# Regrouping the token blocks to 256/384/384, moving the first expert gather one group earlier, and carrying the gate-spread buffers into the dense phase

A Trainium2 kernel in Tile, reviewed for correctness before it was run.

## The reference

~~~python
import math
import jax
import jax.numpy as jnp
from jax import lax
import numpy as np
D_MODEL = 1024
BATCH = 1
SEQ = 1024
DEPTH = 1
D_MIX = D_MODEL
CONV_CH = D_MIX // 2
CONV_GROUPS = 8
CONV_K = 3
N_HEADS = 8
N_KV_HEADS = 2
HEAD_DIM = 64
ATTN_WIDTH = N_HEADS * HEAD_DIM
KV_WIDTH = N_KV_HEADS * HEAD_DIM
IN_WIDTH = 3 * CONV_CH + ATTN_WIDTH + 2 * KV_WIDTH
WINDOW = 128
BLOCK = 128
N_BUCKETS = 32
MAX_DISTANCE = 128
PEER_HEADS = 8
PEER_NKEYS = 128
PEER_EXPERTS = PEER_NKEYS * PEER_NKEYS
PEER_DK = 128
PEER_TOPK = 16
PEER_CHUNK = 128
EPS = 1e-6
kernel_name = 'hymba_conv_swa_peer_adaln_block'
def rms_norm(x, g):
    xf = x.astype(jnp.float32)
    y = xf * lax.rsqrt(jnp.mean(xf * xf, axis=-1, keepdims=True) + EPS)
    return (y * g.astype(jnp.float32)).astype(x.dtype)
def group_rms_norm(y, g, n_groups):
    w = y.shape[-1]
    yg = y.reshape(y.shape[:-1] + (n_groups, w // n_groups))
    return rms_norm(yg, g.reshape(n_groups, w // n_groups)).reshape(y.shape)
def t5_bucket(dist):
    max_exact = N_BUCKETS // 2
    d = jnp.maximum(dist, 1).astype(jnp.float32)
    large = max_exact + (jnp.log(d / max_exact) / math.log(MAX_DISTANCE / max_exact)
                         * (N_BUCKETS - max_exact)).astype(jnp.int32)
    large = jnp.minimum(large, N_BUCKETS - 1)
    return jnp.where(dist < max_exact, dist, large)
def short_conv(b_gate, c_gate, h, conv_w):
    u = c_gate * h
    s = u.shape[1]
    up = jnp.pad(u, ((0, 0), (CONV_K - 1, 0), (0, 0)))
    y = conv_w[0] * up[:, 0:s]
    for j in range(1, CONV_K):
        y = y + conv_w[j] * up[:, j:j + s]
    return b_gate * y
def window_attention(q, k, v, rel_bias, sinks):
    bsz, s = q.shape[0], q.shape[1]
    nb = s // BLOCK
    grp = N_HEADS // N_KV_HEADS
    qb = q.reshape(bsz, nb, BLOCK, N_KV_HEADS, grp, HEAD_DIM)
    kb = k.reshape(bsz, nb, BLOCK, N_KV_HEADS, HEAD_DIM)
    vb = v.reshape(bsz, nb, BLOCK, N_KV_HEADS, HEAD_DIM)
    def with_prev(t):
        prev = jnp.concatenate([jnp.zeros_like(t[:, :1]), t[:, :-1]], axis=1)
        return jnp.concatenate([prev, t], axis=2)
    kw = with_prev(kb)
    vw = with_prev(vb)
    scores = jnp.einsum('bnqkgd,bnjkd->bnkgqj', qb, kw).astype(jnp.float32) * (HEAD_DIM ** -0.5)
    qi = jnp.arange(BLOCK)[:, None]
    kj = jnp.arange(2 * BLOCK)[None, :]
    dist = qi + BLOCK - kj
    bias = rel_bias.astype(jnp.float32)[t5_bucket(jnp.maximum(dist, 0))]
    bias = bias.transpose(2, 0, 1).reshape(N_KV_HEADS, grp, BLOCK, 2 * BLOCK)
    blk = jnp.arange(nb)[:, None, None]
    valid = (dist >= 0) & (dist < WINDOW) & (blk * BLOCK - BLOCK + kj >= 0)
    scores = jnp.where(valid[None, :, None, None], scores + bias, -jnp.inf)
    sink = sinks.astype(jnp.float32).reshape(N_KV_HEADS, grp)[None, None, :, :, None]
    m = jnp.maximum(scores.max(axis=-1), sink)
    p = jnp.exp(scores - m[..., None])
    denom = p.sum(axis=-1) + jnp.exp(sink - m)
    o = jnp.einsum('bnkgqj,bnjkd->bnkgqd', p, vw.astype(jnp.float32)) / denom[..., None]
    o = o.transpose(0, 1, 4, 2, 3, 5).reshape(bsz, s, ATTN_WIDTH)
    return o.astype(q.dtype)
def peer_ffn(h, wq, keys, u_tab, v_tab):
    bsz, s, d = h.shape
    def chunk(ht):
        t = ht.shape[0]
        q = (ht @ wq).reshape(t, PEER_HEADS, 2, PEER_DK)
        sa = jnp.einsum('thd,hnd->thn', q[:, :, 0], keys[0]).astype(jnp.float32)
        sb = jnp.einsum('thd,hnd->thn', q[:, :, 1], keys[1]).astype(jnp.float32)
        va, ia = lax.top_k(sa, PEER_TOPK)
        vb, ib = lax.top_k(sb, PEER_TOPK)
        cand = (va[..., :, None] + vb[..., None, :]).reshape(t, PEER_HEADS, PEER_TOPK * PEER_TOPK)
        cidx = (ia[..., :, None] * PEER_NKEYS + ib[..., None, :]).reshape(t, PEER_HEADS, PEER_TOPK * PEER_TOPK)
        top, pos = lax.top_k(cand, PEER_TOPK)
        eidx = jnp.take_along_axis(cidx, pos, axis=-1)
        g = jax.nn.softmax(top, axis=-1).astype(ht.dtype)
        u = u_tab[eidx]
        v = v_tab[eidx]
        a = jax.nn.gelu(jnp.einsum('thkd,td->thk', u, ht))
        return jnp.einsum('thk,thkd->td', g * a, v)
    out = lax.map(chunk, h.reshape(-1, PEER_CHUNK, d))
    return out.reshape(bsz, s, d)
def setup_inputs(seed: int = 0) -> dict:
    key = jax.random.key(seed)
    ks = jax.random.split(key, 20)
    f32 = jnp.float32
    nrm = lambda k, shp, sc: jax.random.normal(k, shp, f32) * sc
    return {
        'x': nrm(ks[0], (BATCH, SEQ, D_MODEL), 1.0),
        'c': nrm(ks[1], (BATCH, D_MODEL), 1.0),
        'w_ada': nrm(ks[2], (DEPTH, D_MODEL, 6 * D_MODEL), 0.5 * D_MODEL ** -0.5),
        'b_ada': nrm(ks[3], (DEPTH, 6 * D_MODEL), 0.02),
        'norm1_g': 1.0 + nrm(ks[4], (DEPTH, D_MODEL), 0.1),
        'w_in': nrm(ks[5], (DEPTH, D_MODEL, IN_WIDTH), D_MODEL ** -0.5),
        'conv_w': nrm(ks[6], (DEPTH, CONV_K, CONV_CH), CONV_K ** -0.5),
        'q_norm_g': 1.0 + nrm(ks[7], (DEPTH, HEAD_DIM), 0.1),
        'k_norm_g': 1.0 + nrm(ks[8], (DEPTH, HEAD_DIM), 0.1),
        'sinks': nrm(ks[9], (DEPTH, N_HEADS), 0.5),
        'rel_bias': nrm(ks[10], (N_BUCKETS, N_HEADS), 0.5),
        'conv_out_g': 1.0 + nrm(ks[11], (DEPTH, CONV_CH), 0.1),
        'attn_out_g': 1.0 + nrm(ks[12], (DEPTH, ATTN_WIDTH), 0.1),
        'w_out': nrm(ks[13], (DEPTH, D_MIX, D_MODEL), D_MIX ** -0.5),
        'norm2_g': 1.0 + nrm(ks[14], (DEPTH, D_MODEL), 0.1),
        'peer_wq': nrm(ks[15], (DEPTH, D_MODEL, PEER_HEADS * 2 * PEER_DK), D_MODEL ** -0.5),
        'peer_keys': nrm(ks[16], (DEPTH, 2, PEER_HEADS, PEER_NKEYS, PEER_DK), PEER_DK ** -0.5),
        'peer_u': nrm(ks[17], (DEPTH, PEER_EXPERTS, D_MODEL), D_MODEL ** -0.5),
        'peer_v': nrm(ks[18], (DEPTH, PEER_EXPERTS, D_MODEL), 0.5),
    }
def reference(x, c, w_ada, b_ada, norm1_g, w_in, conv_w, q_norm_g, k_norm_g, sinks, rel_bias,
              conv_out_g, attn_out_g, w_out, norm2_g, peer_wq, peer_keys, peer_u, peer_v):
    bsz, s, _ = x.shape
    cond = jax.nn.silu(c)
    splits = [CONV_CH, 2 * CONV_CH, 3 * CONV_CH, 3 * CONV_CH + ATTN_WIDTH,
              3 * CONV_CH + ATTN_WIDTH + KV_WIDTH]
    for l in range(DEPTH):
        mod = cond @ w_ada[l] + b_ada[l]
        sh1, sc1, g1, sh2, sc2, g2 = jnp.split(mod, 6, axis=-1)
        h = rms_norm(x, norm1_g[l]) * (1.0 + sc1[:, None]) + sh1[:, None]
        proj = h @ w_in[l]
        b_gate, c_gate, hc, q, k, v = jnp.split(proj, splits, axis=-1)
        y_conv = short_conv(b_gate, c_gate, hc, conv_w[l])
        q = rms_norm(q.reshape(bsz, s, N_HEADS, HEAD_DIM), q_norm_g[l])
        k = rms_norm(k.reshape(bsz, s, N_KV_HEADS, HEAD_DIM), k_norm_g[l])
        v = v.reshape(bsz, s, N_KV_HEADS, HEAD_DIM)
        y_attn = window_attention(q, k, v, rel_bias, sinks[l])
        mixed = jnp.concatenate([group_rms_norm(y_conv, conv_out_g[l], CONV_GROUPS),
                                 group_rms_norm(y_attn, attn_out_g[l], N_HEADS)], axis=-1)
        x = x + g1[:, None] * (mixed @ w_out[l])
        h2 = rms_norm(x, norm2_g[l]) * (1.0 + sc2[:, None]) + sh2[:, None]
        x = x + g2[:, None] * peer_ffn(h2, peer_wq[l], peer_keys[l], peer_u[l], peer_v[l])
    return x
_drawn_inputs = setup_inputs
def setup_inputs(seed=0):
    import zlib
    import numpy as np
    out = dict(_drawn_inputs(seed))
    spreads = {}
    factors = {'q_norm_g': 4.463, 'k_norm_g': 4.914, 'sinks': 64.0}
    for name, (base, spread) in spreads.items():
        noise = np.random.default_rng([zlib.crc32(name.encode()), seed]).standard_normal(out[name].shape)
        drawn = base * np.exp(spread * noise) if base else spread * noise
        out[name] = jnp.asarray(drawn.astype(out[name].dtype))
    for name, factor in factors.items():
        out[name] = (out[name] * factor).astype(out[name].dtype)
    return out
~~~

## The kernel before

This version passed the check below.

Parts that the change does not touch are left out, as marked.

~~~python
import math
from contextlib import ExitStack
import numpy as np
import concourse.bass as bass
import concourse.tile as tile
from concourse import mybir
from concourse._compat import with_exitstack
F32 = mybir.dt.float32
F32R = mybir.dt.float32r
BF16 = mybir.dt.bfloat16
I32 = mybir.dt.int32
U32 = mybir.dt.uint32
AF = mybir.ActivationFunctionType
ALU = mybir.AluOpType
AX = mybir.AxisListType
PSUM = bass.MemoryType.PSUM
DRAM = bass.MemoryType.DRAM
P = 128
D = 1024
NC = D // P
S = 1024
NH = 8
PH = 8
TOPK = 16
EPS = 1e-6
NEG = -1e30
LOWEST = -3e38
COLS = {}
# ... lines 29 to 31 left out
    COLS[_name] = (_n, _n + _w)
    _n += _w
NCOL = _n
CROWS = [(0, 16), (1, 8), (2, 8), (3, 8), (4, 4), (5, 4), (6, 4), (7, 4)] + [(a, 1) for a in range(8, 16)]
CSTART = np.concatenate([[0], np.cumsum([w for _, w in CROWS])]).tolist()
NCAND = CSTART[-1]
GROUPS = [(0, 384), (384, 384), (768, 256)]
DT0, DT = 128, 576
HN = DT // 2
GTILES = [(0, 128), (704, 64), (768, 128), (896, 128)]
GOFF = np.concatenate([[0], np.cumsum([w for _, w in GTILES])]).tolist()
GT = len(GTILES)
NG = GOFF[-1]
OUTS = {"out": (NG, D), "outT": (P, NC, DT)}
J = 4
TB = 32
HOT = "APVA"
RATEA, RATE = 1.75, 0.5
ORDER = True
BACK = 0
ADA_RATE, ADA0 = 0.3, 0.0
NW = 7
LAG = 0
STEP = 3
SPREAD = 0.94
PRE = 1
FIRST, SECOND = 8, 10
CY, ROWS, EARLY = 0, 1, 0
TM = 384
GPLAN = []
for _gi, (_, _w) in enumerate(GTILES):
    GPLAN += [("h", _gi, 0)] + [("u", _gi, k) for k in range(_w)]
    GPLAN += [("v", _gi, k) for k in range(_w)] + [("g", _gi, 0), ("x", _gi, 0)]
NA = 129
RING = 6
XB = 4
ATT = 0.0
H2U, H2A = 1, 10
GC0 = -7
QB = 4
KLAG = 0
MANUAL = None
@with_exitstack
def hymba_peer_kernel(ctx: ExitStack, tc: tile.TileContext, a, out: bass.AP, outT: bass.AP):
    nc = tc.nc
    V, A, G, PE = nc.vector, nc.scalar, nc.gpsimd, nc.tensor
    const = ctx.enter_context(tc.tile_pool(name="const", bufs=1))
    dram = ctx.enter_context(tc.tile_pool(name="dram", bufs=1, space=DRAM))
    gat = ctx.enter_context(tc.tile_pool(name="gat", bufs=1))
    cols = const.tile([P, NCOL], F32, name="cols")
    nc.sync.dma_start(cols, a["cols"])
    ident = const.tile([P, P], F32, name="ident")
    nc.sync.dma_start(ident, a["ident"])
    iota = const.tile([P, P], F32, name="iota")
    nc.sync.dma_start(iota, a["iota"])
    identr = const.tile([P, P], F32R, name="identr")
    A.copy(identr, ident)
    rank = const.tile([P, 16, 16], BF16, name="rank")
    A.copy(rank, iota[:, 0:16].unsqueeze(2).to_broadcast([P, 16, 16]))
    onesd = const.tile([P, P], F32, name="onesd")
    V.memset(onesd, 1.0 / D)
    ones = const.tile([P, P], F32, name="ones")
    V.memset(ones, 1.0)
    epsc = const.tile([P, 1], F32, name="epsc")
    V.memset(epsc, EPS)
    negsink = const.tile([P, NH], F32, name="negsink")
    mod = const.tile([P, 48], F32, name="mod")
    gs = const.tile([P, 16], F32, name="gs")
    qg8 = const.tile([P, 1], F32, name="qg8")
# ... lines 101 to 104 left out
    x2d = dram.tile([NG, D], F32, name="x2d")
    h2d = dram.tile([NG, D], F32, name="h2d")
    x2t = dram.tile([P, NC, DT], F32, name="x2t")
    g2d = dram.tile([P, D], F32, name="g2d")
    h2s = dram.tile([2, P, NC, DT], F32, name="h2s")
    gd = dram.tile([DT // TB, P, P, TB], F32, name="gd")
    biasd = dram.tile([P, NH, 384], F32, name="biasd")
    cond = const.tile([P, 8], F32, name="cond")
# ... lines 113 to 116 left out
    ba = fe.enter_context(tc.tile_pool(name="ba", bufs=4))
    bb = fe.enter_context(tc.tile_pool(name="bb", bufs=4))
    t1 = fe.enter_context(tc.tile_pool(name="t1", bufs=1))
    tp = fe.enter_context(tc.tile_pool(name="tp", bufs=2))
    wp = fe.enter_context(tc.tile_pool(name="wp", bufs=3))
    hot = ExitStack()
    lv = hot.enter_context(tc.tile_pool(name="lv", bufs=1, side="right"))
    sel = hot.enter_context(tc.tile_pool(name="sel", bufs=1, side="right"))
    gpc = tc.tile_pool(name="gp", bufs=2, space=PSUM, side="right")
    gp = gpc.__enter__()
    pj = fe.enter_context(tc.tile_pool(name="pj", bufs=2, space=PSUM))
    pm = fe.enter_context(tc.tile_pool(name="pm", bufs=3, space=PSUM))
    q0 = tp.tile([P, TM], F32, name="q", bufs=QB)
    V.memset(q0[:, 0:1], 0.0)
    kpH = t1.tile([P, P], F32R, name="kpH")
    kpL = t1.tile([P, P], F32R, name="kpL")
    vpv = t1.tile([P, P], F32, name="vpv")
    upv = t1.tile([P, 4, 2], F32, name="upv")
    V.memset(upv, 0.0)
    stat = t1.tile([P, 5, 10], F32, name="stat")
    nc.sync.dma_start(stat, a["stat"])
    back = t1.tile([10, 5, P], F32, name="back")
    nc.sync.dma_start(back, a["back"])
    done = []
    def ada(parts, ap, ring, sums=None):
        n = 0
        for i in parts:
            acc = sums if sums is not None and i == parts[0] else ap.tile([P, D], F32, name="acc", bufs=1)
            for c in range(NC):
                wt = ring[n % len(ring)]
                n += 1
                nc.sync.dma_start(wt, a["w_ada"][i, :, c, :])
                if c == 0:
                    V.tensor_scalar(acc, wt, cond[:, c:c + 1], None, op0=ALU.mult)
                else:
                    V.scalar_tensor_tensor(acc, wt, cond[:, c:c + 1], acc, op0=ALU.mult, op1=ALU.add)
                yield
            mps = pm.tile([P, 8], F32, name="pm")
            for m in range(NC):
                PE.matmul(mps[:, m:m + 1], acc[:, P * m:P * (m + 1)], ones[:, 0:1], start=True, stop=True)
            V.tensor_add(mod[:, 8 * i:8 * i + 8], mps, cols[:, COLS["b"][0] + 8 * i:COLS["b"][0] + 8 * i + 8])
            if i == 5:
                b2 = ap.tile([P, D], F32, name="b2", bufs=1)
                nc.sync.dma_start(b2, a["b_g2"])
                for h in range(2):
                    ps = pm.tile([P, 512], F32, name="pm")
                    PE.matmul(ps, ones, acc[:, 512 * h:512 * h + 512], start=True, stop=True)
                    V.tensor_add(b2[:, 512 * h:512 * h + 512], ps, b2[:, 512 * h:512 * h + 512])
                nc.sync.dma_start(g2d, b2)
            done.append(i)
            if i == 1:
                V.scalar_tensor_tensor(gs[:, 0:8], mod[:, 8:16], 1.0, colr("g1"), op0=ALU.add, op1=ALU.mult)
            if i == 4:
                V.scalar_tensor_tensor(gs[:, 8:16], mod[:, 32:40], 1.0, colr("g2"), op0=ALU.add, op1=ALU.mult)
    def bias_table(ap):
        relb = ap.tile([32, NH], F32, name="relb", bufs=1)
        nc.sync.dma_start(relb, a["rel_bias"])
        bkt = ap.tile([32, 384], F32, name="bkt", bufs=1)
        nc.sync.dma_start(bkt, a["bucket"])
        bmask = ap.tile([P, 384], F32, name="bmask", bufs=1)
        nc.sync.dma_start(bmask, a["bmask"])
        rb = ap.tile([32, NH, P], F32, name="rb", tag="acc", bufs=1)
        V.tensor_copy(rb, relb.unsqueeze(2).to_broadcast([32, NH, P]))
        for h in range(NH):
            bp = pm.tile([P, 384], F32, name="pm")
            PE.matmul(bp, rb[:, h, :], bkt, start=True, stop=True)
            bt = ap.tile([P, 384], F32, name="bt")
            V.tensor_add(bt, bp, bmask)
            nc.sync.dma_start(biasd[:, h, :], bt)
    shifted = bass.AP(tensor=biasd.tensor, offset=biasd.offset + 127,
                      ap=[[NH * 384 - 1, P], [384, NH], [1, 2 * P]])
    tasks, rest = [], []
    def bg(us):
        for t in list(tasks):
            t[2] += us * t[1]
            while t[2] >= 1.0:
# ... lines 193 to 195 left out
                if end:
                    tasks.remove(t)
                    break
    def drain(t):
        if t in tasks:
            for _ in t[0]:
                pass
            tasks.remove(t)
    def add(gen, rate, credit=0.0):
        t = [gen, rate, credit]
        tasks.append(t)
        return t
    def bigt(pool, name, dt, cnt=2):
        return [pool.tile([P, 4, TM], dt, name=f"{name}{i}", tag="big") for i in range(cnt)]
    def tmp(name, w=TM, **k):
        if name == "q":
            k["bufs"] = QB
        return tp.tile([P, w], F32, name=name, **k)
    def ch(t, c):
        return t[c // 4][:, c % 4, :]
    def proj(wsrc, sH, sL, T):
        bg(24 * T / 2400 + 0.5)
        pt = pj.tile([P, TM], F32, name="pj")
        for h in range(2):
            w = wp.tile([P, 4, P], F32, name="wraw")
            nc.sync.dma_start(w, wsrc[:, 4 * h:4 * h + 4, :])
            wH = wp.tile([P, 4, P], F32R, name="wH")
            wL = wp.tile([P, 4, P], F32R, name="wL")
# ... lines 224 to 230 left out
    def norm_stats(chunk, T):
        pt = pj.tile([P, TM], F32, name="pj")
# ... lines 233 to 265 left out
    def group_stats(chunks, T):
        pt = pj.tile([P, TM], F32, name="pj")
# ... lines 268 to 271 left out
        r = tp.tile([P, TM + 2], F32, name="grs", tag="u", bufs=1)[0:10]
        A.activation(r[:, 0:T], pt[0:10, 0:T], AF.Sqrt, bias=epsc[0:10])
        V.reciprocal(r[:, 0:T], r[:, 0:T])
        def bcast(i):
            bp = pj.tile([P, TM], F32, name="pj")
# ... lines 277 to 279 left out
    def front(t0, T, hs, nxt):
# ... lines 281 to 285 left out
        kH = t1.tile([P, P + TM], F32R, name="kH")
        kL = t1.tile([P, P + TM], F32R, name="kL")
# ... lines 288 to 297 left out
        def conv():
            ys = []
            for cc in range(4):
# ... lines 301 to 303 left out
                u = tp.tile([P, TM + 2], F32, name="u", bufs=1)
# ... lines 305 to 331 left out
        qH = t1.tile([P, 4, TM], F32R, name="qH")
        qL = t1.tile([P, 4, TM], F32R, name="qL")
# ... lines 334 to 337 left out
        vv = t1.tile([P, TM // P + 1, P], F32, name="vv")
        if t0:
            V.tensor_copy(vv[:, 0, :], vpv)
        for b in range(nb):
            tpp = pm.tile([P, P], F32, name="pm")
# ... lines 343 to 345 left out
        bias = t1.tile([P, NH, 2 * P], F32, name="bias", tag="bk")
        nc.sync.dma_start(bias, shifted)
        mc, ma = bigt(bb, "mc", F32R), bigt(bb, "ma", F32R)
        halves = gat.tile([P, 2, 4, 2 * P], F32, name="halves", tag="more")
        def attention():
            for b in range(nb):
# ... lines 352 to 354 left out
                po = pm.tile([P, NH, 64], F32, name="po", bufs=1)
                den = tmp("den", NH)
                for kv in range(2):
# ... lines 358 to 361 left out
                    for c0 in (0, 2):
                        sp = pm.tile([P, 2, 2 * P], F32, name="pm")
# ... lines 364 to 380 left out
                    for c0 in (0, 2):
                        tpp = pm.tile([P, 2, 2, P], F32, name="pm")
                        pT = tp.tile([P, 2, 2, P], F32, name="pT")
# ... lines 384 to 391 left out
                    bg(ATT)
                    yield
                V.reciprocal(den, den)
                o = tmp("o", 512)
# ... lines 396 to 399 left out
                ss = tmp("ss", NH)
                V.tensor_reduce(out=ss, in_=sq.rearrange("p (h d) -> p h d", h=NH), op=ALU.add, axis=AX.X)
                A.activation(ss, ss, AF.Sqrt, scale=1.0 / 64, bias=epsc)
                V.reciprocal(ss, ss)
                V.tensor_tensor(o3, o3, ss.unsqueeze(2).to_broadcast([P, NH, 64]), op=ALU.mult)
                tpp = pm.tile([P, 4, P], F32, name="pm")
                for c in range(4):
                    PE.transpose(tpp[:, c, :], o[:, P * c:P * c + P], ident)
                for c in range(4):
                    mh = ma[0][:, c, P * b:P * b + P]
                    A.activation(mh, tpp[:, c, :], AF.Copy, scale=col("ag", c))
                    V.scalar_tensor_tensor(ma[1][:, c, P * b:P * b + P], tpp[:, c, :], col("ag", c),
                                           mh.bitcast(F32), op0=ALU.mult, op1=ALU.subtract)
                yield
        att = attention()
        due, per = 0.0, 3 * nb / 10.0
        for i, _ in enumerate(cv, PRE):
            if i >= 1:
                due += per
                while due >= 1.0:
                    due -= 1.0
                    next(att, None)
        for _ in att:
            pass
        mH, mL = (mc[0], ma[0]), (mc[1], ma[1])
        while done[-1] not in (3, 5):
            next(rest[0][0])
        if EARLY == 1:
            rn = norm_stats(lambda c: xchunk(c, *nxt), nxt[1]) if nxt else None
        x2T = bigt(ba, "x2T", F32)
        for c in range(NC):
            pt = proj(a["w_out"][c], mH, mL, T)
            V.scalar_tensor_tensor(ch(x2T, c)[:, 0:T], pt, mod[:, 16 + c:17 + c], xchunk(c, t0, T),
                                   op0=ALU.mult, op1=ALU.add)
        if nxt is None:
            ra = [t.rearrange("p c t -> p (c t)")[:, 0:D] for t in bigt(ba, "ringa", F32)]
            rb = gat.tile([P, 2, D], F32, name="ringb", tag="more")
            gtask.append(add(gather(GPLAN[:NA], ra[0:2] + [rb[:, 0, :]], rb[:, 1, :]), RATEA))
        h2 = bigt(bb, "h2H", F32R), bigt(bb, "h2L", F32R)
        h2H, h2L = h2
        def modulate2():
            norm_mod(lambda c: ch(x2T, c)[:, 0:T], lambda c: gs[:, 8 + c:9 + c], lambda c: mod[:, 24 + c:25 + c],
                     h2H, h2L, T, r=r2)
        if EARLY == 2:
            rn = norm_stats(lambda c: xchunk(c, *nxt), nxt[1]) if nxt else None
        r2 = norm_stats(lambda c: ch(x2T, c)[:, 0:T], T)
        if not ROWS:
            modulate2()
        def to_rows(dst, r0, skip, b, srcs, idn):
            for h in range(2):
                tpp = pm.tile([P, 4, P], F32, name="pm")
# ... lines 451 to 458 left out
                A.copy(xt, tpp.rearrange("p c q -> p (c q)"))
                nc.sync.dma_start(dst[r0:r0 + P - skip, 512 * h:512 * h + 512], xt[skip:P, :])
        dcols, dat = slice(d0 - t0, d1 - t0), slice(d0 - DT0, d1 - DT0)
        for b, gi in gblocks.items():
            g0, w = GTILES[gi]
            to_rows(x2d, GOFF[gi], P - w, b, [x2T], ident)
        if d1 > d0:
            for h in range(2):
                nc.sync.dma_start(x2t[:, 4 * h:4 * h + 4, dat], x2T[h][:, :, dcols])
        if ROWS:
            modulate2()
        for b, gi in gblocks.items():
            to_rows(h2d, GOFF[gi], P - GTILES[gi][1], b, [h2H, h2L], identr)
        if d1 > d0:
            for k in range(2):
                for h in range(2):
                    nc.sync.dma_start(h2s[k, :, 4 * h:4 * h + 4, dat], h2[k][h][:, :, dcols].bitcast(F32))
        if EARLY == 0:
            rn = None
        hn = norm1(*nxt, r=rn) if nxt else None
        keysT = t1.tile([P, 2 * PH, P], F32, name="keysT", tag="bk")
        nc.sync.dma_start(keysT, a["keysT"])
        va = [lv.tile([P, 2 * PH, 16], F32, name="va", bufs=5) for b in range(nb)]
        iu = [lv.tile([P, 2 * PH, 16], U32, name="iu", bufs=5) for b in range(nb)]
        def keys(ms, qs):
            sc = []
            for b in range(nb):
                tpp = pm.tile([P, 2, P], F32, name="pm")
                for i, m in enumerate(ms):
                    PE.matmul(tpp[:, i, :], qs[i][:, P * b:P * b + P], keysT[:, m, :], start=True, stop=True)
                s = lv.tile([P, 2, P], F32, name="sc", bufs=4)
                A.copy(s, tpp)
                sc += [(s[:, i, :], va[b][:, m, :], iu[b][:, m, :]) for i, m in enumerate(ms)]
                if b % 2 or b == nb - 1:
                    top16(sc)
                    sc = []
        held = None
        for mm in range(0, 16, 2):
            qs = []
            for m in (mm, mm + 1):
                qq = tmp("q")[:, 0:T]
                A.copy(qq, proj(a["wq"][m], h2H, h2L, T))
                qs.append(qq)
                if held and m % 2 == KLAG:
                    keys(*held)
                    held = None
            held = (mm, mm + 1), qs
        keys(*held)
        def finish_topk():
            for s0, b in blocks:
                r = yield from select(va[b], iu[b])
                lo, hi = max(s0, DT0), min(s0 + P, DT0 + DT)
                if hi > lo:
                    yield from spread(s0, lo - s0, hi - s0, *r)
                if b in gblocks:
                    place(gblocks[b], *r)
                    placed.append(gblocks[b])
        return hn, finish_topk()
    def top16(chains):
        for s, v, u in chains:
# ... lines 519 to 527 left out
    def select(va, iu):
        idf = sel.tile([P, 2 * PH, 16], BF16, name="idf")
# ... lines 530 to 532 left out
        cand = sel.tile([P, PH, NCAND], F32, name="cand")
        def pairs(a0, na, nbb, st):
            o4 = cand[:, :, st:st + na * nbb].rearrange("p h (x y) -> p h x y", y=nbb)
            V.tensor_tensor(o4, va4[:, :, 0, a0:a0 + na].unsqueeze(3).to_broadcast([P, PH, na, nbb]),
                            va4[:, :, 1, 0:nbb].unsqueeze(2).to_broadcast([P, PH, na, nbb]), op=ALU.add)
        pairs(0, 1, 16, 0)
        pairs(1, 3, 8, 16)
        pairs(4, 4, 4, 40)
        pairs(8, 8, 1, 56)
        top = sel.tile([P, PH, 16], F32, name="top")
        pu = sel.tile([P, PH, 16], U32, name="pu")
        yield
        for m0 in range(0, 8, 4):
            top16([(cand[:, m, :], top[:, m, :], pu[:, m, :]) for m in range(m0, m0 + 4)])
            yield
        g = sel.tile([P, PH, 16], F32, name="g")
        V.tensor_tensor(g, top, top[:, :, 0:1].to_broadcast([P, PH, 16]), op=ALU.subtract)
        A.activation(g, g, AF.Exp)
        gsum = sel.tile([P, PH], F32, name="gsum")
        V.tensor_reduce(out=gsum, in_=g, op=ALU.add, axis=AX.X)
        V.reciprocal(gsum, gsum)
        V.tensor_tensor(g, g, gsum.unsqueeze(2).to_broadcast([P, PH, 16]), op=ALU.mult)
        n = PH * 16
        pi = pu.rearrange("p h k -> p (h k)")
        def ft(name, **k):
            return sel.tile([P, n], F32, name=name, **k)
        def bits(op, imm, name):
            u = sel.tile([P, n], U32, name="bits", bufs=2)
# ... lines 561 to 563 left out
            return f
        yield
        aa = bits(ALU.logical_shift_right, 3, "aa")
        a3 = bits(ALU.logical_shift_right, 2, "a3")
# ... lines 568 to 570 left out
        A.copy(pf, pi)
        V.tensor_scalar(aa, aa, -1.0, 3.0, op0=ALU.add, op1=ALU.min)
        V.tensor_scalar(a3, a3, -6.0, 7.0, op0=ALU.add, op1=ALU.min)
        V.scalar_tensor_tensor(aa, aa, 0.0, a3, op0=ALU.max, op1=ALU.max)
        aab = sel.tile([P, n], BF16, name="aab")
        V.scalar_tensor_tensor(aab, pf, -48.0, aa, op0=ALU.add, op1=ALU.max)
        V.scalar_tensor_tensor(st, pf, 16.0, st, op0=ALU.is_ge, op1=ALU.mult)
        V.scalar_tensor_tensor(st3, pf, 40.0, st3, op0=ALU.is_ge, op1=ALU.mult)
# ... lines 579 to 581 left out
        stb = sel.tile([P, n], BF16, name="stb")
        V.tensor_tensor(stb, pf, st, op=ALU.subtract)
        yield
        res = []
        for s, src in ((0, aab), (1, stb)):
            r = ft(f"pick{s}", tag=("a3", "st3")[s])
            hot1 = sel.tile([P, PH, 16, 16], BF16, name="hot1")
            V.tensor_tensor(hot1, src.rearrange("p (h k) -> p h k", h=PH).unsqueeze(2).to_broadcast([P, PH, 16, 16]),
                            rank.unsqueeze(1).to_broadcast([P, PH, 16, 16]), op=ALU.is_equal)
            V.tensor_tensor(hot1, hot1, id4[:, :, s, :].unsqueeze(3).to_broadcast([P, PH, 16, 16]), op=ALU.mult)
            yield
            m = 8
            while m > 1:
                V.tensor_tensor(hot1[:, :, 0:m, :], hot1[:, :, 0:m, :], hot1[:, :, m:2 * m, :], op=ALU.add)
                m //= 2
            V.tensor_tensor(r.rearrange("p (h k) -> p h k", h=PH), hot1[:, :, 0, :], hot1[:, :, 1, :], op=ALU.add)
            yield
            res.append(r)
        return res[0], res[1], g.rearrange("p h k -> p (h k)")
    eidx = const.tile([P, GT, P], I32, name="eidx")
    gate = const.tile([P, GT, P], F32, name="gate")
    env, placed, gtask, aws = {}, [], [], {}
    def place(gi, ia, ib, g):
        V.scalar_tensor_tensor(ia, ia, 128.0, ib, op0=ALU.mult, op1=ALU.add)
        w = GTILES[gi][1]
        if w == P:
            V.tensor_copy(eidx[:, gi, :], ia)
            V.tensor_copy(gate[:, gi, :], g)
            return
        V.tensor_copy(eidx[w:P, gi, 0:w], ia[w:P, w:P])
        V.tensor_copy(gate[w:P, gi, 0:w], g[w:P, w:P])
        low = sel.tile([P, P // 2], I32, name="low", tag="bits", bufs=2)
        V.tensor_copy(low[w:P, :], ia[w:P, 0:w])
        nc.sync.dma_start(eidx[0:w, gi, 0:w], low[w:P, :])
        nc.sync.dma_start(gate[0:w, gi, 0:w], g[w:P, 0:w])
    def spread(s0, p0, p1, ia, ib, g):
        gb = env["gb"]
        pat = HOT
        tps = gp.tile([P, 3, P], F32, name="gps")
        for k, src in enumerate((ia, ib, g)):
            PE.transpose(tps[:, k, :], src, ident)
        tr = gb.tile([P, 3, P], F32, name="tr", bufs=2)
        A.copy(tr, tps)
        ng = gb.tile([P, 2, P], F32, name="ng", bufs=1)
        A.activation(ng, tps[:, 0:3:2, :], AF.Copy, scale=-1.0)
        for q in range(p0 // TB, p1 // TB):
            stage = gat.tile([P, P, TB], F32, name="stage")
            for t4 in range(0, TB, 4):
                ps = gp.tile([P, 4, P], F32, name="gps")
                ois = []
                for x in range(4):
                    t = q * TB + t4 + x
                    oi = gb.tile([P, P], F32, name="oi", bufs=6)
                    who = pat[t % len(pat)]
# ... lines 636 to 638 left out
                    else:
                        (G if who == "P" else V).tensor_scalar(oi, iota, tr[:, 0, t:t + 1], tr[:, 2, t:t + 1],
                                                               op0=ALU.is_equal, op1=ALU.mult)
                    ois.append(oi)
                t = q * TB + t4
                oj = gb.tile([P, 4, P], F32, name="oj", bufs=2)
                V.tensor_tensor(oj, iota.unsqueeze(1).to_broadcast([P, 4, P]),
                                tr[:, 1, t:t + 4].unsqueeze(2).to_broadcast([P, 4, P]), op=ALU.is_equal)
                for x in range(4):
                    PE.matmul(ps[:, x, :], ois[x], oj[:, x, :], start=True, stop=True)
                A.copy(stage[:, :, t4:t4 + 4], ps.rearrange("p t j -> p j t"))
                yield
            nc.sync.dma_start(gd[(s0 - DT0) // TB + q], stage)
    def gather(plan, slots, held=None):
        state = {"n": 0}
# ... lines 654 to 677 left out
        for kind, gi, k in plan:
            while gi not in placed:
                yield
            while at < len(plan) and len(ring) < len(slots) - 1 and plan[at][1] in placed:
                ring.append(fetch(plan[at]))
                at += 1
            r = ring.pop(0)
            w = GTILES[gi][1]
            if kind == "h":
                h2 = held if held is not None else env["pq"].tile([P, D], F32, name="pq")
                A.copy(h2, r)
                aws[gi] = gat.tile([P, P], F32, name="aw", bufs=2)
            elif kind == "u":
                V.tensor_tensor_reduce(out=r, in0=r, in1=h2, op0=ALU.mult, op1=ALU.add, scale=1.0,
                                       scalar=0.0, accum_out=aws[gi][:, k:k + 1])
            elif kind == "v" and k == 0:
                aw = aws[gi]
                acc = env["pq"].tile([P, D], F32, name="pq")
                A.activation(aw[:, 0:w], aw[:, 0:w], AF.Gelu_apprx_tanh)
                V.tensor_tensor(aw[:, 0:w], aw[:, 0:w], gate[:, gi, 0:w], op=ALU.mult)
                V.tensor_scalar(acc, r, aw[:, 0:1], None, op0=ALU.mult)
            elif kind == "v":
                V.scalar_tensor_tensor(acc, r, aw[:, k:k + 1], acc, op0=ALU.mult, op1=ALU.add)
            elif kind == "g":
                V.tensor_tensor(acc, acc, r, op=ALU.mult)
            else:
                at_out = out[GOFF[gi]:GOFF[gi] + w, :]
                V.tensor_tensor(r[P - w:P, :], acc[P - w:P, :], r[P - w:P, :], op=ALU.add)
                G.dma_start(at_out, r[P - w:P, :])
                if w < P:
                    A.copy(r[0:w, :], acc[0:w, :])
                    G.dma_start(at_out, r[0:w, :], accum_op=ALU.add)
            yield
    def dense(tail):
        es = ExitStack()
        da = es.enter_context(tc.tile_pool(name="da", bufs=1, reuse_waits="tile"))
        pa = es.enter_context(tc.tile_pool(name="pa", bufs=3, space=PSUM, side="right", reuse_waits="tile"))
        env["pq"] = es.enter_context(tc.tile_pool(name="pq", bufs=1, space=PSUM, side="right", reuse_waits="tile"))
        n = HN
        W, GG, AT, GW = {}, {}, {}, {}
        U = {}
        def usplit(j, mid=None, post=None, ahead=False):
            fresh = ahead or NW + 2 <= j < P
            if fresh:
                U[j] = []
            for h in range(2):
                if fresh:
                    raw = da.tile([P, 4, P], F32, name="uraw", bufs=2)
                    nc.sync.dma_start(raw, a["uT"][j, :, 4 * h:4 * h + 4, :])
                    uH = da.tile([P, 4, P], F32R, name="uH", bufs=4)
                    uL = da.tile([P, 4, P], F32R, name="uL", bufs=4)
                    A.copy(uH, raw)
                    G.tensor_tensor(uL, raw, uH.bitcast(F32), op=ALU.subtract)
                    U[j].append((uH, uL))
                if not ahead:
                    bg(3.2)
                if (mid, post)[h]:
                    (mid, post)[h]()
        def up(j):
            for s in range(2):
                AT[j, s] = pa.tile([P, 512], F32, name="pa")
# ... lines 739 to 745 left out
        def gload(g):
            if g < P // J:
                gt = gts[g % 2]
                GG[g] = gt
                step = 3
                for b in range(0, DT // TB, step):
                    nc.sync.dma_start(gt[:, b:b + step, :],
                                      gd[b:b + step, :, J * g:J * g + J, :].rearrange("b i j t -> i b (j t)"))
                    yield
        def weigh1(j):
            gw = GW[j] = gws[j % 2]
            for s in range(2):
                pt = AT.pop((j, s))[:, 0:n]
                A.activation(pt, pt, AF.Gelu_apprx_tanh)
                V.tensor_tensor(gw[:, s * n:s * n + n].rearrange("p (b t) -> p b t", t=TB),
                                pt.rearrange("p (b t) -> p b t", t=TB),
                                GG[j // J][:, s * n // TB:(s + 1) * n // TB, (j % J) * TB:(j % J) * TB + TB],
                                op=ALU.mult)
        def weigh2(j):
# ... lines 765 to 767 left out
            V.tensor_tensor(wL, gw, wH.bitcast(F32), op=ALU.subtract)
            W[j] = (wH, wL)
        VV = {}
        def vload(g, dh, x):
            j = J * g + x
            if j == P - 1 and dh == 1:
                raw = da.tile([P, 512], F32, name="uraw", bufs=2)
                vH = da.tile([P, 512], F32R, name="uH", bufs=4)
                vL = da.tile([P, 512], F32R, name="uL", bufs=4)
            else:
                raw = dp.tile([P, 512], F32, name="vraw", bufs=2)
                vH = dp.tile([P, 512], F32R, name="vdH", bufs=7)
                vL = dp.tile([P, 512], F32R, name="vdL", bufs=7)
            nc.sync.dma_start(raw, a["v"].rearrange("(i j) d -> j i d", j=P)[j, :, 512 * dh:512 * dh + 512])
            A.copy(vH, raw)
            V.tensor_tensor(vL, raw, vH.bitcast(F32), op=ALU.subtract)
            VV[j, dh] = (vH, vL)
        def down(g, dh, extra):
            js = range(J * g, J * g + J)
            for x in range(4):
                for s in range(2):
                    bg(1.6)
                    next(extra, None)
                    pt = pv.tile([P, 512], F32, name="pv")
                    m = 0
                    for j in js:
                        vH, vL = VV[j, dh]
                        for l, r in ((vH, W[j][0]), (vH, W[j][1]), (vL, W[j][0])):
                            PE.matmul(pt[:, 0:n], l[:, P * x:P * x + P], r[:, s * n:s * n + n],
                                      start=(m == 0), stop=(m == 3 * J - 1))
                            m += 1
                    adds.append((g, 4 * dh + x, s, pt[:, 0:n]))
                    if len(adds) > LAG:
                        flush()
# ... lines 802 to 804 left out
        def flush():
            g, dc, s, pt = adds.pop(0)
            if not accs:
                accs.append(dp.tile([P, NC, DT], F32, name="dacc"))
# ... lines 809 to 811 left out
            else:
                V.tensor_tensor(dst, dst, pt, op=ALU.add)
            if g == last:
                V.scalar_tensor_tensor(dst, dst, mod[:, 40 + dc:41 + dc], fin[dc][:, s * n:s * n + n],
                                       op0=ALU.mult, op1=ALU.add)
                A.dma_start(outT[:, dc, s * n:s * n + n], dst)
        def final_rows(dh):
            for x in range(4):
                t = fin[4 * dh + x] = da.tile([P, DT], F32, name=f"x2r{dh}{x}", tag=f"h2{dh}{x}")
                nc.sync.dma_start(t, x2t[:, 4 * dh + x, :])
        def finale():
            vload(last, 0, 0)
            weigh1(P - 2)
            yield
            vload(last, 0, 1)
            weigh2(P - 2)
            yield
            vload(last, 0, 2)
            weigh1(P - 1)
            yield
        def vloads(g, dh, xs):
            for x in xs:
                vload(g, dh, x)
                yield
        h2 = [[None] * NC, [None] * NC]
        order = [(c, k) for c in range(NC) for k in range(2)]
        def place_h2(cks):
            for c, k in cks:
                h2[k][c] = da.tile([P, DT], F32R, name=f"h2{k}{c}")
        def load_h2(cks):
            for c, k in cks:
                nc.sync.dma_start(h2[k][c].bitcast(F32), h2s[k, :, c, :])
        place_h2(order[:1])
        load_h2(order[:1])
        usplit(0, ahead=True)
        wdH = [da.tile([P, DT], F32R, name=f"wdH{x}") for x in range(NW)]
        gws = [da.tile([P, DT], F32, name=f"gw{x}") for x in range(2)]
        place_h2(order[15:])
        place_h2(order[1:6])
        gts = [da.tile([P, DT // TB, J * TB], F32, name=f"gt{x}") for x in range(2)]
        place_h2(order[6:15])
        wdL = [da.tile([P, DT], F32R, name=f"wdL{x}") for x in range(NW)]
# ... lines 854 to 864 left out
                for _ in gload(1):
                    pass
            if j <= NW:
                weigh1(j)
            if j < NW:
                weigh2(j)
        rows = gat.tile([P, 4, D], F32, name="rows", tag="stage")
        more = gat.tile([P, 2, D], F32, name="more")
        slots = [rows[:, x, :] for x in range(4)] + [more[:, x, :] for x in range(2)]
        add(gather(GPLAN[NA:], slots), RATE, GC0)
        m = 0
        for i, _ in enumerate(tail):
            bg(2.0)
            if i % STEP == 0 and m < NW:
                ahead(m)
                m += 1
        for j in range(m, NW + 2):
            ahead(j)
        hot.close()
        dp = es.enter_context(tc.tile_pool(name="dp", bufs=1, reuse_waits="tile"))
        pv = es.enter_context(tc.tile_pool(name="pv", bufs=3, space=PSUM))
        with tc.manual_schedule(engines=MANUAL):
            for j in range(J, P + 1):
                g, ph = j // J - 1, j % J
                end = j >= P - 1
                if not end:
                    for x in ((0, 1), (2, 3), (), ())[ph]:
                        vload(g, 0, x)
# ... lines 893 to 907 left out
                else:
# ... lines 909 to 914 left out
                    down(last, j - P + 1, iter(()))
            while adds:
                flush()
            while tasks:
                bg(1.0)
        es.close()
    nxts = GROUPS[1:] + [None]
    with tc.tile_pool(name="ada", bufs=2, side="right") as ap:
        T0 = GROUPS[0][1]
        wt = gat.tile([P, 4, D], F32, name="wt", tag="stage")
        slots = [wt[:, c, :] for c in range(4)]
        x0 = bigt(bb, "x0", F32)
        wide = [t.rearrange("p c t -> p (c t)")[:, 0:D] for t in bigt(ba, "wringa", F32) + bigt(bb, "wringb", F32)]
        first = ada((1, 0), ap, slots[0:3] + wide, slots[3])
        for _ in range(FIRST):
            next(first)
        for h in range(2):
            nc.sync.dma_start(x0[h][:, :, 0:T0], a["xT"][:, 4 * h:4 * h + 4, 0:T0])
        def x0c(c):
            return ch(x0, c)[:, 0:T0]
        for _ in range(SECOND - FIRST):
            next(first)
        r0 = norm_stats(x0c, T0)
        for c in range(NC):
            G.tensor_tensor(x0c(c), x0c(c), r0[:, 0:T0], op=ALU.mult)
        for _ in first:
            pass
        hs = norm1(*GROUPS[0], x0c)
        bias_table(ap)
        rest.append(add(ada((2, 4, 3, 5), ap, slots), ADA_RATE, ADA0))
        hs, prev = front(*GROUPS[0], hs, nxts[0])
        for t in rest:
            drain(t)
    gbc = tc.tile_pool(name="gb", bufs=1, side="right")
    env["gb"] = gbc.__enter__()
    for (t0, T), nxt in zip(GROUPS[1:], nxts[1:]):
        prev = add(prev, SPREAD)
        hs, ft = front(t0, T, hs, nxt)
        drain(prev)
        prev = ft
    drain(gtask[0])
    gbc.__exit__(None, None, None)
    gpc.__exit__(None, None, None)
    fe.close()
    dense(prev)
def _bucket(dist):
    d = np.maximum(dist, 1).astype(np.float32)
    large = 16 + (np.log(d / np.float32(16)) / np.float32(math.log(8)) * np.float32(16)).astype(np.int32)
    return np.where(dist < 16, dist, np.minimum(large, 31))
def _layout(i):
# ... lines 965 to 969 left out
    for cc in range(4):
        for s in (512, 1024, 0):
            chunks.append(w_in[:, s + P * cc:s + P * cc + P])
    w_in = np.stack(chunks)
    def cut(w):
        return f(w.reshape(NC, P, -1, P).transpose(2, 1, 0, 3))
    def colm(v):
        return v.reshape(-1, P).T
    cols = np.concatenate([
        colm(i["c"][0]), colm(i["norm1_g"][0]), colm(i["norm2_g"][0]), colm(i["b_ada"][0]),
        i["conv_w"][0].reshape(12, P).T, colm(i["conv_out_g"][0]), colm(i["attn_out_g"][0]),
        np.tile(i["q_norm_g"][0], 2)[:, None], np.tile(i["k_norm_g"][0], 2)[:, None],
        np.tile(i["sinks"][0], (P, 1))], axis=1)
# ... lines 983 to 989 left out
    return {
        "xT": f(x.T.reshape(NC, P, S).transpose(1, 0, 2)),
        "cols": f(cols),
        "w_ada": f(i["w_ada"][0].reshape(NC, P, 6, D).transpose(2, 1, 0, 3)),
        "b_g2": f(np.broadcast_to(i["b_ada"][0, 5 * D:], (P, D))),
        "w_in": f(w_in.reshape(18, NC, P, P).transpose(0, 2, 1, 3)),
        "w_out": cut(i["w_out"][0]),
        "wq": cut(i["peer_wq"][0]),
        "keysT": f(i["peer_keys"][0].transpose(3, 1, 0, 2).reshape(P, 16, P)),
        "rel_bias": f(i["rel_bias"]),
        "u": f(i["peer_u"][0]),
        "uT": f(i["peer_u"][0].reshape(P, P, NC, P).transpose(1, 3, 2, 0)),
        "v": f(i["peer_v"][0]),
        "ident": np.eye(P, dtype=np.float32),
# ... lines 1004 to 1009 left out
def kernel(**inputs):
# ... lines 1011 to 1014 left out
    aps = {k: nc.dram_tensor(f"in_{k}", v.shape, mybir.dt.from_np(v.dtype), kind="ExternalInput").ap()
           for k, v in arrays.items()}
    outs = [nc.dram_tensor(n, w, F32, kind="ExternalOutput").ap() for n, w in OUTS.items()]
# ... lines 1018 to 1027 left out
~~~

## The change

The token groups become 256, 384 and 384 wide, so that the first group is short and the gather of tile 0's experts can run during the second group's front instead of the last one's. The gather holds its activation row block in a two-bank PSUM pool, which then gives its banks to the gate-spread pool. The last group now contains tokens 640 to 703, so the spread's PSUM, SBUF and staging pools stay open while the tail is interleaved with the first dense steps. The expert-up weights are also loaded with one DMA per step instead of two.

~~~diff
--- before.py
+++ after.py
@@ -34,9 +34,9 @@
 NCOL = _n
 CROWS = [(0, 16), (1, 8), (2, 8), (3, 8), (4, 4), (5, 4), (6, 4), (7, 4)] + [(a, 1) for a in range(8, 16)]
 CSTART = np.concatenate([[0], np.cumsum([w for _, w in CROWS])]).tolist()
 NCAND = CSTART[-1]
-GROUPS = [(0, 384), (384, 384), (768, 256)]
+GROUPS = [(0, 256), (256, 384), (640, 384)]
 DT0, DT = 128, 576
 HN = DT // 2
 GTILES = [(0, 128), (704, 64), (768, 128), (896, 128)]
 GOFF = np.concatenate([[0], np.cumsum([w for _, w in GTILES])]).tolist()
@@ -44,10 +44,10 @@
 NG = GOFF[-1]
 OUTS = {"out": (NG, D), "outT": (P, NC, DT)}
 J = 4
 TB = 32
-HOT = "APVA"
-RATEA, RATE = 1.75, 0.5
+HOT = "APVAVAPV"
+RATEA, RATE = 0.85, 0.5
 ORDER = True
 BACK = 0
 ADA_RATE, ADA0 = 0.3, 0.0
 NW = 7
@@ -121,10 +121,11 @@
     wp = fe.enter_context(tc.tile_pool(name="wp", bufs=3))
     hot = ExitStack()
     lv = hot.enter_context(tc.tile_pool(name="lv", bufs=1, side="right"))
     sel = hot.enter_context(tc.tile_pool(name="sel", bufs=1, side="right"))
+    hpc = tc.tile_pool(name="hp", bufs=1, space=PSUM, side="right")
     gpc = tc.tile_pool(name="gp", bufs=2, space=PSUM, side="right")
-    gp = gpc.__enter__()
+    hp = hpc.__enter__()
     pj = fe.enter_context(tc.tile_pool(name="pj", bufs=2, space=PSUM))
     pm = fe.enter_context(tc.tile_pool(name="pm", bufs=3, space=PSUM))
     q0 = tp.tile([P, TM], F32, name="q", bufs=QB)
     V.memset(q0[:, 0:1], 0.0)
@@ -430,12 +431,8 @@
         for c in range(NC):
             pt = proj(a["w_out"][c], mH, mL, T)
             V.scalar_tensor_tensor(ch(x2T, c)[:, 0:T], pt, mod[:, 16 + c:17 + c], xchunk(c, t0, T),
                                    op0=ALU.mult, op1=ALU.add)
-        if nxt is None:
-            ra = [t.rearrange("p c t -> p (c t)")[:, 0:D] for t in bigt(ba, "ringa", F32)]
-            rb = gat.tile([P, 2, D], F32, name="ringb", tag="more")
-            gtask.append(add(gather(GPLAN[:NA], ra[0:2] + [rb[:, 0, :]], rb[:, 1, :]), RATEA))
         h2 = bigt(bb, "h2H", F32R), bigt(bb, "h2L", F32R)
         h2H, h2L = h2
         def modulate2():
             norm_mod(lambda c: ch(x2T, c)[:, 0:T], lambda c: gs[:, 8 + c:9 + c], lambda c: mod[:, 24 + c:25 + c],
@@ -508,8 +505,11 @@
             for s0, b in blocks:
                 r = yield from select(va[b], iu[b])
                 lo, hi = max(s0, DT0), min(s0 + P, DT0 + DT)
                 if hi > lo:
+                    while gtask[0] in tasks:
+                        yield
+                    spread_room()
                     yield from spread(s0, lo - s0, hi - s0, *r)
                 if b in gblocks:
                     place(gblocks[b], *r)
                     placed.append(gblocks[b])
@@ -599,9 +599,9 @@
             res.append(r)
         return res[0], res[1], g.rearrange("p h k -> p (h k)")
     eidx = const.tile([P, GT, P], I32, name="eidx")
     gate = const.tile([P, GT, P], F32, name="gate")
-    env, placed, gtask, aws = {}, [], [], {}
+    env, placed, gtask, aws = {"stage": gat}, [], [], {}
     def place(gi, ia, ib, g):
         V.scalar_tensor_tensor(ia, ia, 128.0, ib, op0=ALU.mult, op1=ALU.add)
         w = GTILES[gi][1]
         if w == P:
@@ -613,20 +613,26 @@
         low = sel.tile([P, P // 2], I32, name="low", tag="bits", bufs=2)
         V.tensor_copy(low[w:P, :], ia[w:P, 0:w])
         nc.sync.dma_start(eidx[0:w, gi, 0:w], low[w:P, :])
         nc.sync.dma_start(gate[0:w, gi, 0:w], g[w:P, 0:w])
+    def spread_room():
+        if "gp" not in env:
+            drain(gtask[0])
+            hpc.__exit__(None, None, None)
+            env["gp"] = gpc.__enter__()
     def spread(s0, p0, p1, ia, ib, g):
         gb = env["gb"]
         pat = HOT
+        gp = env["gp"]
         tps = gp.tile([P, 3, P], F32, name="gps")
         for k, src in enumerate((ia, ib, g)):
             PE.transpose(tps[:, k, :], src, ident)
         tr = gb.tile([P, 3, P], F32, name="tr", bufs=2)
         A.copy(tr, tps)
         ng = gb.tile([P, 2, P], F32, name="ng", bufs=1)
         A.activation(ng, tps[:, 0:3:2, :], AF.Copy, scale=-1.0)
         for q in range(p0 // TB, p1 // TB):
-            stage = gat.tile([P, P, TB], F32, name="stage")
+            stage = env["stage"].tile([P, P, TB], F32, name="stage", bufs=1)
             for t4 in range(0, TB, 4):
                 ps = gp.tile([P, 4, P], F32, name="gps")
                 ois = []
                 for x in range(4):
@@ -710,10 +716,10 @@
             yield
     def dense(tail):
         es = ExitStack()
         da = es.enter_context(tc.tile_pool(name="da", bufs=1, reuse_waits="tile"))
-        pa = es.enter_context(tc.tile_pool(name="pa", bufs=3, space=PSUM, side="right", reuse_waits="tile"))
-        env["pq"] = es.enter_context(tc.tile_pool(name="pq", bufs=1, space=PSUM, side="right", reuse_waits="tile"))
+        pa = es.enter_context(tc.tile_pool(name="pa", bufs=3, space=PSUM, reuse_waits="tile"))
+        env["pq"] = es.enter_context(tc.tile_pool(name="pq", bufs=1, space=PSUM, reuse_waits="tile"))
         n = HN
         W, GG, AT, GW = {}, {}, {}, {}
         U = {}
         def usplit(j, mid=None, post=None, ahead=False):
@@ -721,10 +727,12 @@
             if fresh:
                 U[j] = []
             for h in range(2):
                 if fresh:
-                    raw = da.tile([P, 4, P], F32, name="uraw", bufs=2)
-                    nc.sync.dma_start(raw, a["uT"][j, :, 4 * h:4 * h + 4, :])
+                    if h == 0:
+                        both = da.tile([P, NC, P], F32, name="uraw", bufs=2)
+                        nc.sync.dma_start(both, a["uT"][j])
+                    raw = both[:, 4 * h:4 * h + 4, :]
                     uH = da.tile([P, 4, P], F32R, name="uH", bufs=4)
                     uL = da.tile([P, 4, P], F32R, name="uL", bufs=4)
                     A.copy(uH, raw)
                     G.tensor_tensor(uL, raw, uH.bitcast(F32), op=ALU.subtract)
@@ -770,9 +778,9 @@
         VV = {}
         def vload(g, dh, x):
             j = J * g + x
             if j == P - 1 and dh == 1:
-                raw = da.tile([P, 512], F32, name="uraw", bufs=2)
+                raw = da.tile([P, 2, 512], F32, name="uraw", bufs=2)[:, 0, :]
                 vH = da.tile([P, 512], F32R, name="uH", bufs=4)
                 vL = da.tile([P, 512], F32R, name="uL", bufs=4)
             else:
                 raw = dp.tile([P, 512], F32, name="vraw", bufs=2)
@@ -867,8 +875,10 @@
             if j <= NW:
                 weigh1(j)
             if j < NW:
                 weigh2(j)
+        tbc = tc.tile_pool(name="tb", bufs=1, side="right")
+        env["stage"] = tbc.__enter__()
         rows = gat.tile([P, 4, D], F32, name="rows", tag="stage")
         more = gat.tile([P, 2, D], F32, name="more")
         slots = [rows[:, x, :] for x in range(4)] + [more[:, x, :] for x in range(2)]
         add(gather(GPLAN[NA:], slots), RATE, GC0)
@@ -879,11 +889,14 @@
                 ahead(m)
                 m += 1
         for j in range(m, NW + 2):
             ahead(j)
+        tbc.__exit__(None, None, None)
+        gbc.__exit__(None, None, None)
+        gpc.__exit__(None, None, None)
         hot.close()
         dp = es.enter_context(tc.tile_pool(name="dp", bufs=1, reuse_waits="tile"))
-        pv = es.enter_context(tc.tile_pool(name="pv", bufs=3, space=PSUM))
+        pv = es.enter_context(tc.tile_pool(name="pv", bufs=3, space=PSUM, side="right"))
         with tc.manual_schedule(engines=MANUAL):
             for j in range(J, P + 1):
                 g, ph = j // J - 1, j % J
                 end = j >= P - 1
@@ -948,14 +961,16 @@
     gbc = tc.tile_pool(name="gb", bufs=1, side="right")
     env["gb"] = gbc.__enter__()
     for (t0, T), nxt in zip(GROUPS[1:], nxts[1:]):
         prev = add(prev, SPREAD)
+        if not gtask:
+            early = gat.tile([P, 4, D], F32, name="early", tag="stage")
+            gtask.append(add(gather(GPLAN[:NA], [early[:, x, :] for x in range(4)], hp.tile([P, D], F32, name="held")),
+                             RATEA))
         hs, ft = front(t0, T, hs, nxt)
+        spread_room()
         drain(prev)
         prev = ft
-    drain(gtask[0])
-    gbc.__exit__(None, None, None)
-    gpc.__exit__(None, None, None)
     fe.close()
     dense(prev)
 def _bucket(dist):
     d = np.maximum(dist, 1).astype(np.float32)
~~~

## The check

The check is the build for the chip, then a run in the instruction-level simulator with its race detector on. The run must end, and the outputs must be finite and agree with the reference within bounds. The ways it can end:

A. it passes
B. a data race: two accesses to the same memory (SBUF, PSUM or DRAM) that nothing orders, a PSUM bank conflict among them
C. a semaphore race: a wait that different increments can meet, or an increment or clear that is not ordered with a wait and can change what the wait sees
D. deadlock or hang: instructions wait on each other for ever, whether the build finds the cycle, the simulator stops, or the run times out
E. NaN or inf turns up in an output or on the way
F. wrong values: finite, but they differ from the reference by more than the check allows
G. a read of memory that was never written or still holds another tile's data, or an access out of bounds
H. the build refuses the kernel: no space, an operand or instruction that the hardware rules do not allow, or a check of the builder such as low-precision accumulation
I. the chip stops the program with an error

## The review, before the run

**PSUM banks.**
- In the front, `hp` holds [P, 1024] fp32, which is 2 banks. `pj` holds 2, `pm` 3 and `po` 1, so the total is 8.
- `spread_room` closes `hp` before opening `gp` (2 banks), both on the right side.
- In the dense phase, `pa` 3 + `pq` 2 + `gp` 2 = 7. After `gpc.__exit__`, `pv` adds 3, giving 8. Safe.

**SBUF.**
- The right-hand pools held in the tail were opened as lv, sel, gb, tb and close in reverse order.
- Now the tail also holds `gb` and `tb`. `da` is about 114 KiB with the doubled `uraw`, `gat` 25, `tb` 16, `gb` 11, sel about 12, lv about 14 to 16, and const about 8.
- That is roughly 202 KiB of the 208 KiB the Trainium skill's SBUF page gives as usable. It is tight but seems to fit.

**Early gather.**
- `early` shares the `stage` slot of `gat` with `wt`, whose user is drained first.
- Block 0 needs no spread (lo = hi = 128), so tile 0 can be placed.
- Block 128 then waits at `while gtask[0] in tasks` until the gather has ended. This needs block 0 to precede block 128 in `blocks`, whose construction is not shown. With the opposite order `drain(gtask[0])` would never end.
- Front 1 gives about 42 projections × 4.34 = 182 units. At 0.85 that is about 155 steps for 129 entries, so the select and placement come well before the final drain.
- `held` in PSUM is the only PSUM input of `tensor_tensor_reduce`. Safe.

**Other slots.**
- `va`/`iu` have 5 buffers against 3 + 3 live blocks, as before. The old block's select is traced early enough to free one.
- `uraw` is now [P, 8, 128]. Both halves are read from the same `both`, and the `vload` reuse slices 512 of 1024. Safe.
- The row and column pieces for 640..703 and 704..767 map to `dat` 512..576 and tile 1. Safe.

**The gate table `gd`.** This deserves the least trust.
- Previously the last group was 768..1023, which only gathers. Every block of `gd` had therefore been written before `dense`.
- Now the last group starts at 640. For that block lo = 640 and hi = 704, so `spread(640, 0, 64)` writes `gd` blocks (640−128)/32 = 16 and 17.
- `front` returns `finish_topk()` as a generator that has not started. It reaches `dense(prev)` as `tail`, so this spread is traced inside `for i, _ in enumerate(tail)`.
- At i = 0 the tail has reached only the first yield of its first `select`. The loop then calls `ahead(0)`, because `i % STEP == 0`.
- `ahead(0)` runs `weigh1(0)`, which reads `GG[0]` over both halves of 288 tokens, that is, all 18 blocks. `gload(0)` must therefore already have been traced.
- Its last DMA reads `gd[15:18, :, 0:4, :]`, of which blocks 16 and 17 have no earlier write. `gload(1)`, also inside `ahead`, is exposed in the same way.
- The select needs about nine yields, and the spread 2 × 8 more. The writes therefore come many trips after the read.

Tile derives its ordering from the traced order. It sees a read followed by a write and makes the late spread wait for the load. It cannot turn that into write-before-read, so there is no race or deadlock here.

The load brings in never-written DRAM, which the simulator fills with NaN. `weigh1` multiplies gelu output by it into `gw`, `weigh2` splits that, and `down` spreads it into the `outT` columns for tokens 640..703. No visible line of the loop moves the load, and `STEP`, `NW` and the `weigh1` condition are unchanged.

Keeping `gp`, `gb` and `tb` open gives the late spread its buffers, but nothing delays the consumer. The visible symptom should be NaN in the gated activations. A checker that names the unwritten read itself would report the same fault under G.

A 5%, B 2%, C 1%, D 7%, E 46%, F 6%, G 25%, H 7%, I 1%.

Forecast: E.

## The result

The version produced NaN or inf.

~~~text
NonfiniteError: gd_88 has 32768 nan elements, 66.66666666666666%
~~~

## Why

**The fault.** The new line `GROUPS = [(0, 256), (256, 384), (640, 384)]` puts tokens 640 to 703 in the last group, while `DT0, DT = 128, 576` still makes them dense tokens. In `finish_topk`, the block with s0 = 640 gets lo = 640 and hi = 704, so it calls `spread(640, 0, 64, ...)`. That call writes `gd[(s0 - DT0) // TB + q]` for q = 0 and 1, which are blocks 16 and 17 of the 18.

The spread of the last group is not traced during any front. `front` returns an unstarted generator, and `dense(prev)` walks it as `tail`. Before the change the last group was 768 to 1023, which has no dense tokens. All of `gd` was then written before `dense` began.

**Order of events.** In `for i, _ in enumerate(tail)`, trip i = 0 has run the tail only to the first `yield` of its first `select`. Because `i % STEP == 0`, `ahead(0)` follows and reaches `weigh1(j)`. That function reads `GG[j // J]` over both halves of 288 tokens, so `gload(0)` has been traced by then.

A `select` yields nine times and each `q` of the spread yields eight times before its `nc.sync.dma_start(gd[...], stage)`. Even if block 640 comes first in `blocks`, the write of block 16 is traced after trip 16. Tile orders accesses as they are traced, so it makes this write wait for the earlier load. It cannot turn the pair round.

**The message.** `gload` issues one DMA per `step = 3` blocks. Each block contributes 128 × 4 × 32 = 16384 elements, so one DMA reads 49152. The DMA with b = 15 reads blocks 15, 16 and 17. Block 15 was written by the second group: s0 = 512 writes blocks 12 to 15, before `dense` begins. Blocks 16 and 17 still hold the simulator's NaN fill: 2 × 16384 = 32768 elements, or 66.67% of the read. Both figures match the message exactly, and it names `gd`.

**Repair.** None is shown. The smallest is one of order (not run): trace every `gload`, and so every `ahead`, only after the tail has traced its two `gd` stores. For example, `spread` could set a flag once it has traced the store to `gd` block 17, and that flag would gate `ahead(m)` in the tail loop. The later `for j in range(m, NW + 2)` loop already picks up the steps that were skipped. If `gload(0)` sits in the omitted lines ahead of the loop, it must move as well. This would put the missing producer ahead of its reader.

Filling `gd` with zeros beforehand would remove the NaN but not the wrong order. The early loads would then give tokens 640 to 703 zero gates for the experts that those loads cover.

Putting the old `GROUPS` back would also remove the fault (not run), but it gives up the regrouping.

**No part in it.** `HOT`, `RATEA`, the merged `uraw` load, the `hp`/`gp` exchange, the early gather and the sides of the PSUM pools do not order the `gd` loads. Keeping `gp`, `gb` and `tb` open gives the late spread its buffers but does not delay its reader.

**Not settled.** The DMA has the same size for every g, so the message does not say whether g = 0 or g = 1 was caught; code order favours g = 0. The run stopped here, so whether the rest of the change gives right values is not known.

## On a chip

It would do harm: the early loads would bring whatever bytes the `gd` allocation held in blocks 16 and 17, and those stale gates would enter the sums that become `outT` for tokens 640 to 703. This rests on the code's order of load before store; what that DRAM would hold on a chip is nowhere shown, so the result could be finite and wrong or non-finite.

## The review in hindsight

The forecast was right, and so was the cause. The deciding step was the arithmetic "`spread(640, 0, 64)` writes `gd` blocks (640−128)/32 = 16 and 17", joined to the observation that `front` returns an unstarted generator that reaches `dense` as `tail`. It then followed the tail loop trip by trip and named the very DMA, `gd[15:18, :, 0:4, :]`, that fits the reported count.

One real flaw is in where the symptom would show. The review said "The visible symptom should be NaN in the gated activations." The tool reported the NaN on `gd` itself, at the load, one step before `weigh1`. The review could have worked out the share: two of three blocks, 32768 of 49152 elements, would have told any reader of the message which range of blocks the transfer covered. It kept 25% for G because an unwritten read might be reported as such. The tool reported it as NaN, which is E.

## What to carry to other kernels

When a change moves work from one phase to a later, interleaved one, list each DRAM table that work writes and find the first traced read of every block. Tile orders accesses as the code traces them, so a load traced before its store stays before it; keeping pools open for the late writer does not help the early reader. After changing group boundaries, recompute which blocks of each table every group writes. When a tool gives a NaN count and share, compare them with the block and transfer sizes of each load to narrow down the transfer.
